# A change to a kernel

A Trainium2 kernel in Tile for eight cores. Each change is traced through the code before it is run; then its result is given, and at the end why.

## The inputs

From the reference program:

~~~python
D_MODEL = 2048
BATCH = 1
SEQ = 256
DEPTH = 2
HEAD_DIM = 128
N_A = DEPTH // 2
N_B = DEPTH - N_A
N_HEADS_A = 12
N_KV_A = 2
HPG_A = N_HEADS_A // N_KV_A
CMP_LEN = 32
CMP_STRIDE = 16
CMP_HIDDEN = 256
SLC_BLK = 64
N_SEL = 16
WIN_A = 512
Q_BLK_A = 64
DIL_CONFIGS = ((128, 1), (512, 4), (2048, 16))
N_DIL_GROUPS = len(DIL_CONFIGS)
DIL_HEADS = 4
N_KV_B = DIL_HEADS
Q_BLK_B = 128
N_MEM = 256
N_MEM_HEADS = 4
D_FF = -(-(8 * D_MODEL) // (3 * 256)) * 256
ROPE_THETA = 10000.0
EPS = 1e-6
NEG_INF = -1e30
TINY = 1e-30
A_Q = N_HEADS_A * HEAD_DIM
A_KV = 6 * N_KV_A * HEAD_DIM
A_GATE = 3 * N_HEADS_A
MEM_Q = N_MEM_HEADS * HEAD_DIM
A_IN = A_Q + A_KV + A_GATE + MEM_Q
A_OUT_IN = A_Q + MEM_Q
B_Q = N_DIL_GROUPS * DIL_HEADS * HEAD_DIM
B_IN = B_Q + MEM_Q
B_OUT_IN = DIL_HEADS * HEAD_DIM + MEM_Q
kernel_name = "yoco_nsa_dilated_mem_swiglu"
~~~

The reference program's inputs, by name, type and shape, before any split over the cores:

~~~text
x: bfloat16 [1, 256, 2048]
mem: bfloat16 [1, 256, 2048]
a_norm_attn: bfloat16 [1, 2048]
a_w_in: bfloat16 [1, 2048, 3620]
a_gate_bias: bfloat16 [1, 36]
a_cmp_pe_k: bfloat16 [1, 32, 128]
a_cmp_w1_k: bfloat16 [1, 4096, 256]
a_cmp_w2_k: bfloat16 [1, 256, 128]
a_cmp_pe_v: bfloat16 [1, 32, 128]
a_cmp_w1_v: bfloat16 [1, 4096, 256]
a_cmp_w2_v: bfloat16 [1, 256, 128]
a_norm_mem: bfloat16 [1, 2048]
a_w_mem_kv: bfloat16 [1, 2048, 1024]
a_w_out: bfloat16 [1, 2048, 2048]
a_norm_ffn: bfloat16 [1, 2048]
a_w_gate: bfloat16 [1, 2048, 5632]
a_w_up: bfloat16 [1, 2048, 5632]
a_w_down: bfloat16 [1, 5632, 2048]
kv_norm: bfloat16 [2048]
w_kv_shared: bfloat16 [2048, 1024]
b_norm_attn: bfloat16 [1, 2048]
b_w_in: bfloat16 [1, 2048, 2048]
b_norm_mem: bfloat16 [1, 2048]
b_w_mem_kv: bfloat16 [1, 2048, 1024]
b_w_out: bfloat16 [1, 1024, 2048]
b_norm_ffn: bfloat16 [1, 2048]
b_w_gate: bfloat16 [1, 2048, 5632]
b_w_up: bfloat16 [1, 2048, 5632]
b_w_down: bfloat16 [1, 5632, 2048]
final_norm: bfloat16 [2048]
~~~

## The kernel

This version passes the check below. Parts that the changes do not touch are left out, as marked.

~~~python
import numpy as np
import ml_dtypes
import concourse.bass as bass
from concourse import mybir
S8 = ("core_a", "core_b", "hbm")
BF = mybir.dt.bfloat16
H = mybir.dt.float16
HS = 1.0 / 16
F32 = mybir.dt.float32
ACT = mybir.ActivationFunctionType
OP = mybir.AluOpType
X = mybir.AxisListType.X
G8 = [list(range(8))]
D = 2048
KT = 16
T = 128
FF = 704
EPS = 1e-6
SCALE = 128 ** -0.5
TINY = 1e-30
NEG = -1e30
def input_shard_spec():
# ... lines 23 to 45 left out
def _consts():
# ... lines 47 to 51 left out
    for c in range(8):
        for h in range(2):
# ... lines 54 to 58 left out
            masks[c, 0:96, (MA0, MA1)[h]:(MA0, MA1)[h] + n] = np.tile(causal, (6, 1))
# ... lines 60 to 62 left out
            masks[c, 0:96, (MC0, MC1)[h]:(MC0, MC1)[h] + nb] = np.tile(cm, (6, 1))
# ... lines 64 to 82 left out
def kernel(tc, ins, outs):
    nc = tc.nc
    out = outs[0]
    V, A, P, PE = nc.vector, nc.scalar, nc.gpsimd, nc.tensor
# ... lines 87 to 94 left out
    with tc.sbuf_pool(name="sb", bufs=1) as sb, tc.sbuf_pool(name="wk", bufs=2) as wk, \
            tc.psum_pool(name="ps", bufs=1) as ps, tc.manual_schedule():
        SY = mybir.DependencyInfo(mybir.DependencyClass.Sync, mybir.DependencyReason.DATA)
        chain = []
        def ld(o, i):
            return nc.sync.dma_start(out=o, in_=i)
        def lds(o, i):
            return nc.scalar.dma_start(out=o, in_=i)
        depths = [3]
        def ldw(o, i):
            depth = depths[0]
            d = nc.sync.dma_start(out=o, in_=i)
            if len(chain) >= depth:
                tc.add_manual_dep(d.ins, chain[-depth].ins.name, SY, reason="paced load")
            chain.append(d)
            return d
        def bank(name, dt=F32):
            return ps.tile([128, 512 if dt == F32 else 1024], dt, name=name, tag="b", bufs=8)
        early2 = sb.tile([128, 2 * KT * FF], BF, name="early2", tag="wgu")
        xin = [early2[:, D * h:D * h + D] for h in range(2)]
        ident = sb.tile([128, 128], BF, name="ident")
        gsrc0 = sb.tile([16, 128], BF, name="gsrc0")
        gsrc = sb.tile([86, 128], BF, name="gsrc")
        cs = sb.tile([128, 2, 256], F32, name="cs")
        fl = sb.tile([128, 6], F32, name="fl")
        gnames = ("a_norm_attn", "a_norm_mem", "kv_norm", "b_norm_attn", "b_norm_mem", "a_norm_ffn", "b_norm_ffn", "final_norm")
        def ld_gain(i):
            n = gnames[i]
            v = ins[n] if n in ("kv_norm", "final_norm") else ins[n][0]
            o = 16 * i if i < 5 else 80 + 2 * (i - 5)
            ld(gsrc[o:o + (16 if i < 5 else 2), :], v.rearrange("(k p) -> k p", p=128))
        ld(xin[0], ins["x"][0, 0:128, :])
        lds(ident[:], id_d[:, :])
# ... lines 128 to 130 left out
        wkt = sb.tile([128, KT, 128], BF, name="wkt")
        ok_ = sp * 128 + ((sp + 2) // 8) * 256 + 1536
        ld(wkt[:], win[:, :, bass.ds(ok_, 128)])
        wv = sb.tile([128, KT, 64], BF, name="wv")
        ov = sp * 64 + (sp // 4) * 256 + 2304
        ld(wv[:], win[:, :, bass.ds(ov, 64)])
        pes = sb.tile([8, 128], BF, name="pes")
# ... lines 138 to 141 left out
        wq = sb.tile([128, KT, 256], BF, name="wq")
# ... lines 143 to 146 left out
        early = sb.tile([128, 6 * D], H, name="early", tag="wdown")
# ... lines 148 to 152 left out
        xo = wk.tile([128, 2, 256], BF, name="xo", tag="qc")
        w1 = sb.tile([128, 2, 4, 256], BF, name="w1")
        w2 = sb.tile([128, 2, 2, 128], BF, name="w2")
        for i, n in enumerate("kv"):
            ldw(w1[:, i], ins[f"a_cmp_w1_{n}"][0].rearrange("(l p) c -> p l c", p=128))
        wg = sb.tile([128, KT, 36], BF, name="wg")
# ... lines 159 to 161 left out
        wmem = [sb.tile([128, KT, 128], BF, name="wmema", tag="wmem"), sb.tile([128, KT, 128], BF, name="wmemb", tag="wkt")]
        def load_wmem(l):
            src = ins["ab"[l] + "_w_mem_kv"][0].rearrange("(k p) c -> p k c", p=128)
            for k in range(0, KT, 4):
                ldw(wmem[l][:, k:k + 4], src[:, k:k + 4])
                if l == 0 and k == 4:
                    ld_gain(6)
                    ld_gain(7)
        def load_wout(l):
            kt = 16 if l == "a" else 8
            t = sb.tile([128, kt, 256], BF, name=f"wout{l}", tag="wq")
            src = ins[f"{l}_w_out"][0].rearrange("(k p) c -> p k c", p=128)
            for k in range(0, kt, 4):
                ldw(t[:, k:k + 4], src[:, k:k + 4])
            return t
        GU = {}
        gu_off = {"X": 0, "G0": 384, "U0": 640, "G1": 896, "U1": 1152}
        def new_gu():
            t = sb.tile([128, 2 * KT * FF], BF, name="wgu", tag="wgu")
            for n, o in gu_off.items():
                c = 384 if n == "X" else 256
                GU[n] = t[:, KT * o:KT * (o + c)].rearrange("p (k c) -> p k c", k=KT)
        def gu_tile(mt, k):
            n, i = {0: ("G0", 0), 1: ("G0", 1), 2: ("G1", 0), 3: ("G1", 1), 4: ("X", 0), 5: ("X", 1), 6: ("X", 2),
                    7: ("U0", 0), 8: ("U0", 1), 9: ("U1", 0), 10: ("U1", 1)}[mt]
            return GU[n][:, k, 128 * i:128 * i + 128]
        def load_gu(l, *names):
            gs = ins[f"{l}_w_gate"][0].rearrange("(k p) c -> p k c", p=128)
            us = ins[f"{l}_w_up"][0].rearrange("(k p) c -> p k c", p=128)
            for n in names:
                parts = {"X": ((0, gs, 512, 192), (192, us, 0, 192)), "G0": ((0, gs, 0, 256),), "G1": ((0, gs, 256, 256),),
                         "U0": ((0, us, 192, 256),), "U1": ((0, us, 448, 256),)}[n]
                for k in range(0, KT, 4):
                    for o, src, c, w in parts:
                        ldw(GU[n][:, k:k + 4, o:o + w], src[:, k:k + 4, c:c + w])
        def load_dn(l):
            wdt = sb.tile([128, 6, D], BF, name=f"wdown{l}", tag="wdown")
            ds_ = ins[f"{l}_w_down"][0]
            for k in range(5):
                for j in range(2):
                    ldw(wdt[:, k, 1024 * j:1024 * j + 1024], ds_[128 * k:128 * k + 128, 1024 * j:1024 * j + 1024])
            ldw(wdt[0:64, 5, :], ds_[640:704, :])
            return wdt
        load_wmem(0)
        gb = sb.tile([1, 36], BF, name="gb")
        ld(gb[:], ins["a_gate_bias"][:, :])
        hm = sb.tile([96, 6], F32, name="hm")
        ld(hm[:], hm_d[:, :])
        masks = sb.tile([128, MEND], BF, name="masks")
# ... lines 211 to 219 left out
        identh = sb.tile([128, 128], H, name="identh")
        V.tensor_copy(identh[:], ident[:])
        ones_r = sb.tile([1, 128], BF, name="ones_r")
        V.memset(ones_r[:], 1.0)
        ones_c = sb.tile([128, 1], BF, name="ones_c")
        V.memset(ones_c[:], 1.0)
        mhalf = sb.tile([128, 1], F32, name="mhalf")
        V.memset(mhalf[:], -0.5)
        onesf = sb.tile([128, 128], F32, name="onesf")
        V.memset(onesf[:], 1.0)
        exp6 = sb.tile([32, 2, 96], F32, name="exp6")
# ... lines 231 to 233 left out
        def warm(n):
            p = bank("warm")
            for _ in range(n):
                PE.matmul(p[:, 0:512], lhsT=ident[:], rhs=ident[:].unsqueeze(1).to_broadcast([128, 4, 128]), start=True, stop=True)
        qpadb = [sb.tile([128, 16, 32], H, name=f"qpadb{h}") for h in range(2)]
# ... lines 239 to 241 left out
        g_at = sb.tile([128, 16], F32, name="g_at")
        def g_at_rows():
            tp = bank("tpg", BF)
            PE.transpose(tp[:, 0:16], gsrc0[:], ident[0:16, 0:16])
            V.tensor_copy(g_at[:], tp[:, 0:16])
        gains = sb.tile([128, 86], F32, name="gains")
        def gain_rows():
            tp = bank("tpg", BF)
            PE.transpose(tp[:, 0:86], gsrc[:], ident[0:86, 0:86])
            V.tensor_copy(gains[:], tp[:, 0:86])
        _, g_mem, g_kv, g_b, g_memb = (gains[:, 16 * i:16 * i + 16] for i in range(5))
        g_ffa, g_ffb, g_fin = (gains[:, 80 + 2 * i:82 + 2 * i] for i in range(3))
        def rope_base(i, h):
            t = wk.tile([128, 2, 128], F32, name="rt", tag="rt", bufs=4)
            tok = slice(128 * h, 128 * h + 128)
            P.tensor_scalar(out=t[:, 0], in0=cs[:, 0, tok], scalar1=fl[:, 2 * i:2 * i + 1], scalar2=fl[:, 2 * i + 1:2 * i + 2],
                            op0=OP.mult, op1=OP.add)
            P.tensor_scalar(out=t[:, 1], in0=cs[:, 1, tok], scalar1=fl[:, 2 * i:2 * i + 1], scalar2=None, op0=OP.mult)
            return t
        def rope_scale(t, rb):
            V.tensor_tensor(out=t[:], in0=t[:], in1=rb.unsqueeze(1).to_broadcast([128, 2, 128]), op=OP.mult)
        def bcast_col(col, dst):
            dgf = wk.tile([128, 128], F32, name="dgf", tag="rb", bufs=1)
            V.tensor_scalar(out=dgf[:], in0=ident[:], scalar1=col, scalar2=None, op0=OP.mult)
            p = bank("rbp")
            PE.matmul(p[:, 0:128], lhsT=onesf[:], rhs=dgf[:], start=True, stop=True)
            V.tensor_copy(dst, p[:, 0:128])
        xT = sb.tile([128, KT, 256], H, name="xT", tag="xT")
        xlo = early[:, 0:4096].rearrange("p (k t) -> p k t", k=KT)
        sqj = early[:, 4096:6144]
        mT0 = sb.tile([128, KT, 128], H, name="mT0", tag="h2_all1")
        mT1 = [sb.tile([128, 8, 128], H, name=f"mT1{j}", tag=f"dn{j}_all1") for j in range(2)]
        def mT(h, j):
            return mT0[:, 8 * j:8 * j + 8] if h == 0 else mT1[j][:]
        ctile = early[:, 6144:8192].bitcast(F32).rearrange("p (a t) -> p a t", a=4)
        hT = [sb.tile([128, 2, T], F32, name=f"hT{h}") for h in range(2)]
        rxb, rxc, xb, rta = {}, {}, {}, {}
        def prep_x(h):
            tok = slice(128 * h, 128 * h + 128)
            ss = wk.tile([128, 4], F32, name="ssx")
            if h == 0:
                V.scalar_tensor_tensor(out=sqj.rearrange("p (k t) -> p k t", k=KT), in0=xin[h].rearrange("p (k t) -> p k t", k=KT), scalar=1.0,
                                       in1=xin[h].rearrange("p (k t) -> p k t", k=KT), op0=OP.mult, op1=OP.mult, accum_out=ss[:, 0:1])
            banks = []
            for j in range(2):
                tpx = bank("tpx", BF).rearrange("p (k t) -> p k t", k=8)
                for k in range(8):
                    PE.transpose(tpx[:, k], xin[h][:, 128 * (8 * j + k):128 * (8 * j + k) + 128], ident[:])
                banks.append(tpx)
            if h == 0:
                g_at_rows()
            for k in range(KT):
                A.activation(out=xT[:, k, tok], in_=banks[k // 8][:, k % 8], func=ACT.Copy, scale=g_at[:, k:k + 1])
            xb[h] = (banks, ss)
        def prep_sq(h):
            A.activation(out=sqj.rearrange("p (k t) -> p k t", k=KT), in_=xin[h].rearrange("p (k t) -> p k t", k=KT), func=ACT.Square, accum_out=xb[h][1][:, 0:1])
        def prep_lo(h, k0, k1):
            tok = slice(128 * h, 128 * h + 128)
            for k in range(k0, k1):
                V.scalar_tensor_tensor(out=xlo[:, k, tok], in0=xb[h][0][k // 8][:, k % 8], scalar=g_at[:, k:k + 1], in1=xT[:, k, tok], op0=OP.mult, op1=OP.subtract)
        def prep_r1(h):
            ss = xb[h][1]
            rc_ = sb.tile([128, 1], F32, name=f"rxc{h}")
            V.tensor_scalar(out=ss[:, 1:2], in0=ss[:, 0:1], scalar1=1.0 / D, scalar2=EPS, op0=OP.mult, op1=OP.add)
            P.tensor_tensor(out=rc_[:], in0=ss[:, 1:2], in1=mhalf[:], op=OP.pow)
            rxc[h] = rc_
        def prep_r2(h):
            rb_ = wk.tile([128, 128], F32, name=f"rxb{h}", tag=f"r{h}", bufs=1)
            bcast_col(rxc[h][:], rb_[:])
            rxb[h] = rb_
            for t in rta[h]:
                rope_scale(t, rxb[h][:])
        def blend(pst, n, dst):
            tb = wk.tile([128, 256], H, name="blt", tag="blt", bufs=1)
            A.activation(out=tb[:, 0:n * 128], in_=pst, func=ACT.Copy)
            tq = bank("tpb", H)
            for i in range(n):
                PE.transpose(tq[:, 128 * i:128 * i + 128], tb[:, 128 * i:128 * i + 128], identh[:])
            V.tensor_scalar(out=dst, in0=tq[:, 0:n * 128], scalar1=fl[:, 5:6], scalar2=None, op0=OP.mult)
            V.scalar_tensor_tensor(out=dst, in0=tb[:, 0:n * 128], scalar=fl[:, 4:5], in1=dst, op0=OP.mult, op1=OP.add)
        def fold(t, g, dve=KT):
            for k in range(KT):
                if k < dve:
                    A.activation(out=t[:, k].bitcast(H), in_=t[:, k], func=ACT.Copy, scale=g[:, k:k + 1])
                else:
                    V.tensor_scalar(out=t[:, k].bitcast(H), in0=t[:, k], scalar1=g[:, k:k + 1], scalar2=None, op0=OP.mult)
                yield
        mshs = {}
        def mem_norm_a(h):
            tok = slice(128 * h, 128 * h + 128)
            src = memin[h]
            ss = wk.tile([128, 2], F32, name="ss")
            A.activation(out=sqj.rearrange("p (k t) -> p k t", k=KT), in_=src.rearrange("p (k t) -> p k t", k=KT), func=ACT.Square, accum_out=ss[:, 0:1])
            mshs[h] = ss
        def mem_norm_r(h):
            ss = mshs[h]
            V.tensor_scalar(out=ss[:, 1:2], in0=ss[:, 0:1], scalar1=1.0 / D, scalar2=EPS, op0=OP.mult, op1=OP.add)
            P.tensor_tensor(out=ss[:, 1:2], in0=ss[:, 1:2], in1=mhalf[:], op=OP.pow)
        def mem_norm_b(h):
            sh = memin[h].bitcast(H)
            V.tensor_scalar(out=sh, in0=memin[h], scalar1=mshs[h][:, 1:2], scalar2=None, op0=OP.mult)
        def mem_norm_c(h):
            tok = slice(128 * h, 128 * h + 128)
            sh = memin[h].bitcast(H)
            for j in range(2):
                tpx = bank("tph", H).rearrange("p (k t) -> p k t", k=8)
                for k in range(8):
                    PE.transpose(tpx[:, k], sh[:, 128 * (8 * j + k):128 * (8 * j + k) + 128], identh[:])
                A.activation(out=mT(h, j), in_=tpx, func=ACT.Copy)
        def mem_mm(l):
            p = bank("mkv")
            for k in range(KT):
                for h in range(2):
                    PE.matmul(p[:, 128 * h:128 * h + 128], lhsT=wmem[l][:, k].bitcast(H), rhs=mT(h, k // 8)[:, k % 8], start=(k == 0 and h == 0), stop=(k == KT - 1 and h == 1))
            return p
        def mem_kv(l, dst):
            blend(mem_mm(l)[:, 0:256], 2, dst)
        def rope(pst, n, tab):
            a = wk.tile([128, 2, 128], F32, name="ra", tag="ra")
            b = wk.tile([128, 2, 128], F32, name="rb", tag="rb", bufs=1)
            p3 = pst.rearrange("p (i t) -> p i t", i=n)
            co, si = (tab[:, j].unsqueeze(1).to_broadcast([128, n, 128]) for j in range(2))
            V.tensor_tensor(out=b[0:64, 0:n], in0=p3[64:128], in1=si[64:128], op=OP.mult)
            V.tensor_tensor(out=b[64:128, 0:n], in0=p3[0:64], in1=si[0:64], op=OP.mult)
            V.tensor_tensor(out=a[:, 0:n], in0=p3, in1=co, op=OP.mult)
            return a, b
        def bcast(cc, sem, o, i, **kw):
            inc = cc.remote_dma_broadcast_einops(o, i, remote_sem=sem, **kw)
            cc.wait_inc(sem, inc, acquire=[o])
        class Stat:
            def __init__(self, ssall, name):
                self.ss, self.name = ssall, name
            def a(self):
                p = bank("str")
                PE.matmul(p[:, 0:1], lhsT=self.ss, rhs=ones8[:, 0:1], start=True, stop=True)
                rc = wk.tile([128, 2], F32, name="rcs", tag="rc")
                V.tensor_scalar(out=rc[:, 0:1], in0=p[:, 0:1], scalar1=HS * HS / D, scalar2=HS * HS * EPS, op0=OP.mult, op1=OP.add)
                P.tensor_tensor(out=rc[:, 1:2], in0=rc[:, 0:1], in1=mhalf[:], op=OP.pow)
                self.dgf = wk.tile([128, 512], H, name="dgf", tag="xq", bufs=1)[:].bitcast(F32)[:, 0:128]
                V.tensor_scalar(out=self.dgf, in0=ident[:], scalar1=rc[:, 1:2], scalar2=None, op0=OP.mult)
            def b(self):
                self.r = wk.tile([128, 128], F32, name=self.name, tag="r" + self.name[-1], bufs=1)
                p = bank("rbp")
                PE.matmul(p[:, 0:128], lhsT=onesf[:], rhs=self.dgf, start=True, stop=True)
                V.tensor_copy(self.r[:], p[:, 0:128])
        def xtile(l, n, h, shape, dt=H):
            return sb.tile(shape, dt, name=f"{n}_all{l}{h}", tag=f"{n}_all{h}")
        def send_h(cc, sems, h, gain, dst, ssdst):
            hsrc = hT[h]
            hb = wk.tile([128, 2, T], H, name="hb", tag="hb", bufs=1)
            sqt = wk.tile([128, 2, T], BF, name="sqt", tag="sqt", bufs=1)
            if gain is None:
                V.tensor_scalar(out=hb[:], in0=hsrc[:], scalar1=HS, scalar2=None, op0=OP.mult)
            else:
                for f in range(2):
                    V.tensor_scalar(out=hb[:, f], in0=hsrc[:, f], scalar1=gain[:, f:f + 1], scalar2=HS, op0=OP.mult, op1=OP.mult)
            A.activation(out=sqt[:], in_=hsrc[:], func=ACT.Square)
            bcast(cc, sems[0], dst, hb[:], repeat="R p f t -> S p R f t")
            def sums():
                p = bank("sts")
                for f in range(2):
                    PE.matmul(p[0:1, 0:T], lhsT=ones_c[:], rhs=sqt[:, f], start=(f == 0), stop=(f == 1))
                s1 = wk.tile([1, T], F32, name="s1", tag="s1", bufs=1)
                A.activation(out=s1[:], in_=p[0:1, 0:T], func=ACT.Copy)
                bcast(cc, sems[1], ssdst, s1[:], repeat="R p f -> S (R p) f")
            return sums
        def out_proj(h, o, w, nh):
            p = bank("op")
            for f in range(2):
                for k in range(nh):
                    PE.matmul(p[:, 128 * f:128 * f + 128], lhsT=w[:, k, 128 * f:128 * f + 128], rhs=o[:, :, k, :], start=(k == 0), stop=(k == nh - 1))
            V.tensor_tensor(out=hT[h][:], in0=hT[h][:], in1=p[:, 0:256].rearrange("p (f t) -> p f t", f=2), op=OP.add)
        acts = {}
        def gu_gen(h, rhs, stat):
            act = wk.tile([128, 6, T], H, name="act", tag="act")
            acts[h] = act
            bk = {}
            slots = {5: "U0", 6: "U1", 7: "U2", 8: "U3", 0: "G0", 1: "G1", 2: "G2", 3: "G3", 9: "W0", 4: "W2", 10: "Z0"}
            def mm(mt):
                n, i = slots[mt]
                if n not in bk:
                    bk[n] = bank("gu" + n).rearrange("p (i t) -> p i t", i=4)
                o = bk[n][:, int(i)]
                for k in range(KT):
                    PE.matmul(o, lhsT=gu_tile(mt, k), rhs=rhs[:, k // 2, k % 2], start=(k == 0), stop=(k == KT - 1))
            lo, hi, al = slice(0, 64), slice(64, 128), slice(0, 128)
            def mulr(o, i, sl, n, dst, f32):
                rb = stat.r[sl].unsqueeze(1).to_broadcast([sl.stop - sl.start, n, 128])
                if f32:
                    V.tensor_tensor(out=o[dst], in0=i, in1=rb, op=OP.mult)
                else:
                    V.scalar_tensor_tensor(out=o[dst], in0=i, scalar=0.5 * HS, in1=rb, op0=OP.mult, op1=OP.mult)
            def gate(parts):
                gr = wk.tile([128, 2, T], F32, name="gr", tag="gr", bufs=2)
                for o, i, sl, n in parts:
                    mulr(gr[:, o:o + n], i, sl, n, sl, True)
                if len(parts) == 2:
                    V.tensor_scalar(out=gr[hi, 1], in0=stat.r[hi], scalar1=0.0, scalar2=None, op0=OP.mult)
                th = wk.tile([128, 2, T], F32, name="th", tag="th", bufs=1)
                A.activation(out=th[:], in_=gr[:], func=ACT.Tanh, scale=0.5)
                return gr, th
            def silu(out, g):
                V.scalar_tensor_tensor(out=out, in0=g[1][:], scalar=1.0, in1=g[0][:], op0=OP.add, op1=OP.mult)
            def new_ur():
                return wk.tile([128, 2, T], H, name="ur", tag="ur", bufs=1)
            mm(5)
            yield
            stat.a()
            mm(6)
            yield
            mm(4)
            yield
            stat.b()
            mm(0)
            yield
            mm(1)
            G, U, W = bk["G"], bk["U"], bk["W"]
            g0 = gate([(0, G[:, 0:2], al, 2)])
            yield
            mm(7)
            silu(g0[0][:], g0)
            g2 = gate([(0, W[:, 2:3], al, 1), (1, U[lo, 0:1], lo, 1)])
            yield
            mm(8)
            ur = new_ur()
            mulr(ur, U[hi, 0:2], hi, 2, lo, False)
            mulr(ur, U[lo, 1:3], lo, 2, hi, False)
            V.tensor_tensor(out=act[:, 0:2], in0=g0[0][:], in1=ur[:], op=OP.mult)
            silu(act[:, 4:6], g2)
            yield
            mm(2)
            yield
            mm(3)
            g1 = gate([(0, G[:, 2:4], al, 2)])
            ur = new_ur()
            mulr(ur, U[hi, 2:4], hi, 2, lo, False)
            mulr(ur[:, 0:1], U[lo, 3:4], lo, 1, hi, False)
            silu(g1[0][:], g1)
            yield
            mm(9)
            mulr(ur[:, 1:2], W[lo, 0:1], lo, 1, hi, False)
            V.tensor_tensor(out=act[:, 2:4], in0=g1[0][:], in1=ur[:], op=OP.mult)
            ur = new_ur()
            mulr(ur[:, 0:1], W[hi, 0:1], hi, 1, lo, False)
            yield
            mm(10)
            Z = bk["Z"]
            mulr(ur[:, 0:1], Z[lo, 0:1], lo, 1, hi, False)
            mulr(ur[:, 1:2], Z[hi, 0:1], hi, 1, lo, False)
            V.tensor_tensor(out=act[:, 4], in0=act[:, 4], in1=ur[:, 0], op=OP.mult)
            V.tensor_tensor(out=act[lo, 5], in0=act[lo, 5], in1=ur[lo, 1], op=OP.mult)
            yield
        def dn_gen(cc, dn, sems, h, wdt):
            act = acts[h]
            for f in range(2):
                part = wk.tile([128, 8, T], H, name="part", tag="part")
                for s4 in range(2):
                    p = bank("dn")
                    for ks in (range(4), (4,), (5,)):
                        for i in range(4):
                            c0 = 256 * (4 * s4 + i) + 128 * f
                            for k in ks:
                                kk = 128 if k < 5 else 64
                                PE.matmul(p[:, 128 * i:128 * i + 128], lhsT=wdt[0:kk, k, c0:c0 + 128], rhs=act[0:kk, k],
                                          start=(k == 0 and i == 0), stop=(k == 5 and i == 3))
                    o = part[:, 4 * s4:4 * s4 + 4].rearrange("p a t -> p (a t)")
                    if s4 == 0:
                        A.activation(out=o, in_=p[:], func=ACT.Copy)
                    else:
                        V.tensor_copy(o, p[:])
                        bcast(cc, sems[f], dn[f], part[:], rearrange="R p S t -> S p R t")
                    yield
        def dn_fin(dn, h):
            p = bank("df")
            for f in range(2):
                for rr in range(8):
                    PE.matmul(p[:, 128 * f:128 * f + 128], lhsT=identh[:], rhs=dn[f][:, rr], start=(rr == 0), stop=(rr == 7))
            V.scalar_tensor_tensor(out=hT[h][:], in0=p[:, 0:256].rearrange("p (f t) -> p f t", f=2), scalar=1.0 / HS, in1=hT[h][:], op0=OP.mult, op1=OP.add)
        def mem_attn(qpads, kvm, osend, nh0):
# ... lines 521 to 525 left out
            st = wk.tile([128, 4], F32, name="stm", tag="stm")
            V.reduce_max(out=st[:, 0:1], in_=sc[:, 0:256], axis=X)
            V.tensor_scalar(out=st[:, 1:2], in0=st[:, 0:1], scalar1=-SCALE, scalar2=None, op0=OP.mult)
            pm = wk.tile([128, 256], H, name="pmm", tag="pmm")
# ... lines 530 to 532 left out
            dg = wk.tile([128, 128], H, name="dgm", tag="dgm")
# ... lines 534 to 538 left out
            pts = wk.tile([128, 2, 128], H, name="ptsm", tag="ptsm")
# ... lines 540 to 560 left out
        ba["mem"] = sb.tile([128, 8, 256], H, name="mem_alla", tag="mem_all")
        def run(g):
            for _ in g:
                pass
        hsil = sb.tile([128, 2, 2, 2, NB], H, name="hsil")
        pe = sb.tile([128, 8], F32, name="pe")
        mss = [sb.tile([128, 256], H, name=f"ms{l}") for l in range(2)]
        gates = sb.tile([96, 2, 2, 3], F32, name="gates")
        with tc.collective(replica_groups=G8, shared_outs=[t[:] for t in ba.values()], sems=19) as cc:
# ... lines 570 to 578 left out
            def kv_mm(h):
                tok = slice(128 * h, 128 * h + 128)
                p = bank("kvp")
                for i, xx in enumerate((xT, xlo)):
                    for k in range(KT):
                        PE.matmul(p[:, 0:128], lhsT=wkt[:, k], rhs=xx[:, k, tok], start=(k == 0 and i == 0), stop=(k == KT - 1 and i == 1))
                for k in range(KT):
                    PE.matmul(p[:, 128:192], lhsT=xT[:, k, tok], rhs=wv[:, k], start=(k == 0), stop=(k == KT - 1))
                pkv[h] = p
            def kv_ev(h):
                p = pkv[h]
                kvs = wk.tile([128, 2, 128], H, name="kvs", tag="kvs")
                vs = wk.tile([128, 64], H, name="vs", tag="vs")
                a, b = rope(p[:, 0:128], 1, rta[h][0])
                V.tensor_tensor(out=a[:, 0], in0=a[:, 0], in1=b[:, 0], op=OP.add)
                A.activation(out=kvs[:, 0], in_=a[:, 0], func=ACT.Copy)
                A.activation(out=vs[:], in_=p[:, 128:192], func=ACT.Copy, scale=rxc[h][:])
                yield
                V.tensor_tensor(out=kvs[:, 1], in0=a[:, 0], in1=kvs[:, 0], op=OP.subtract)
                bcast(cc, next(sem), ba["kv", h][:], kvs[:], repeat="R p w f -> S p R w f")
                bcast(cc, next(sem), ba["v", h][:], vs[:], repeat="R p f -> S p R f")
            pqa = {}
            def q_mm(h, heads=(0, 1)):
                tok = slice(128 * h, 128 * h + 128)
                if 0 in heads:
                    pqa[h] = bank("qp")
                p = pqa[h]
                for i in heads:
                    for j, xx in enumerate((xT, xlo)):
                        for k in range(KT):
                            PE.matmul(p[:, 128 * i:128 * i + 128], lhsT=wq[:, k, 128 * i:128 * i + 128], rhs=xx[:, k, tok], start=(k == 0 and j == 0), stop=(k == KT - 1 and j == 1))
            def q_ev(h):
                p = pqa[h]
                qs = wk.tile([128, 8, 2, 2, 16], H, name="qs", tag="qs")
                a, b = rope(p[:, 0:256], 2, rta[h][1])
                V.tensor_tensor(out=a[:], in0=a[:], in1=b[:], op=OP.add)
                a4 = a[:].rearrange("p i (s t) -> p i s t", s=8)
                qv = qs[:].rearrange("p s w i t -> p w i s t")
                A.activation(out=qv[:, 0], in_=a4, func=ACT.Copy)
                yield
                V.tensor_tensor(out=qv[:, 1], in0=a4, in1=qv[:, 0], op=OP.subtract)
                bcast(cc, next(sem), ba["q", h][:], qs[:].rearrange("p s w i t -> p s (w i) t"), rearrange="R p S i t -> S p R i t")
            def gate_mm():
                xq = wk.tile([128, KT, 32], H, name="xq", tag="xq", bufs=1)
                for h in range(2):
                    V.tensor_tensor(out=xq[:, :, 16 * h:16 * h + 16], in0=xT[:, :, bass.ds(vp * 16 + 128 * h, 16)],
                                    in1=rxb[h][:, bass.ds(vp * 16, 16)].unsqueeze(1).to_broadcast([128, KT, 16]), op=OP.mult)
                p = bank("gps")
                for k in range(KT):
                    PE.matmul(p[0:32, 0:36], lhsT=xq[:, k], rhs=wg[:, k], start=(k == 0), stop=False)
                PE.matmul(p[0:32, 0:36], lhsT=ones_r[0:1, 0:32], rhs=gb[:], start=False, stop=True)
                g16 = wk.tile([32, 36], F32, name="g16", tag="g16", bufs=1)
                V.tensor_copy(g16[:], p[0:32, 0:36])
                return g16
            def gate_ev(g16):
                p = bank("gps2")
                for h in range(2):
                    PE.matmul(p[0:96, 36 * h:36 * h + 36], lhsT=exp6[:, h], rhs=g16[:], start=True, stop=True)
                gm = wk.tile([96, 4, 6, 3], F32, name="gm", tag="gm", bufs=1)
                V.tensor_tensor(out=gm[:], in0=p[0:96, 0:72].rearrange("p (g h b) -> p g h b", g=4, h=6),
                                in1=hm[:].unsqueeze(1).unsqueeze(3).to_broadcast([96, 4, 6, 3]), op=OP.mult)
                gt = gates[:].rearrange("p h g b -> p (h g) b")
                V.reduce_sum(out=gt, in_=gm[:].rearrange("p g h b -> p g b h"), axis=X)
                A.activation(out=gt, in_=gt, func=ACT.Tanh, scale=0.5)
                V.tensor_scalar(out=gt, in0=gt, scalar1=1.0, scalar2=0.5, op0=OP.add, op1=OP.mult)
            def comp_hid(h):
                kv = ba["kv", h]
                nb, b0 = (7, 0) if h == 0 else (8, 7)
                V.tensor_tensor(out=ctile[:, :, 128 * h:128 * h + 128], in0=kv[:, 0:4, 0], in1=kv[:, 0:4, 1], op=OP.add)
                xs = wk.tile([128, 4, 4, 8], H, name="xs", tag="xs", bufs=1)
# ... lines 649 to 660 left out
                hs = wk.tile([128, 64], H, name="hs", tag="hs", bufs=1)
# ... lines 662 to 665 left out
            def attn_a(h):
# ... lines 667 to 670 left out
                qc = wk.tile([128, 2, 16, 16], H, name="qc", tag="qc")
                for w in range(2):
                    V.tensor_copy(qc[:, w].rearrange("p (r i) t -> p r (i t)", i=2), qa[:, :, 2 * w:2 * w + 2].rearrange("p r i t -> p r (i t)"))
                    V.tensor_copy(qpad[h][:, w, :, 0:16], qc[:, w, 12:16])
                nb, b0 = (7, 0) if h == 0 else (8, 7)
                nblk = NB0 if h == 0 else NB
                kvt = [ba["kv", i] for i in range(nk)]
                moff = (MA0, MA1)[h]
# ... lines 679 to 681 left out
                for g in range(2):
                    sc = bank("sca")
                    PE.matmul(sc[0:96, 0:2 * n], lhsT=ident[0:96, 0:96], rhs=masks[0:96, moff:moff + n].unsqueeze(1).to_broadcast([96, 2, n]), start=True, stop=False)
                    for br in range(2):
                        for kt in range(nk):
                            o = br * n + kt * 128
                            for a_, b_ in ((0, 0), (0, 1), (1, 0)):
                                PE.matmul(sc[0:96, o:o + 128], lhsT=ql[g][a_], rhs=kvt[kt][:, 4 + 2 * br + g, b_], start=False, stop=(br == 1 and kt == nk - 1 and a_ == 1))
                    scs.append(sc)
                yield
                st = wk.tile([96, 24], F32, name="sta", tag="sta")
# ... lines 693 to 697 left out
                th = wk.tile([128, 64], F32, name="thc", tag="thc", bufs=1)
# ... lines 699 to 711 left out
                kc = wk.tile([128, 2, 16], H, name="kc", tag="kc")
                vc = wk.tile([16, 256], H, name="vc", tag="vc")
# ... lines 714 to 725 left out
                prt = wk.tile([96, 2, 2, 256], H, name="pr", tag="prt")
                pc = wk.tile([96, 2, 16], H, name="pc", tag="pc")
# ... lines 728 to 740 left out
                for g in range(2):
                    dg = wk.tile([96, 3, 96], H, name="dg", tag="dg")
# ... lines 743 to 750 left out
                    pq = wk.tile([128, 4, 96], H, name="pts", tag="pts")
# ... lines 752 to 754 left out
                pcs = wk.tile([16, 192], H, name="pcs", tag="pcs", bufs=1)
# ... lines 756 to 767 left out
            osa = [sb.tile([128, 16, 16], H, name=f"osend{h}") for h in range(2)]
            def attn_a_mem(h):
                yield from mem_attn([qpad[h][:, 0], qpad[h][:, 1]], ba["mem"], osa[h], 12)
            def steps(g, n):
                for _ in range(n):
                    next(g)
            def weave(main, side, every):
                for i, _ in enumerate(main):
                    if i % every == every - 1:
                        next(side, None)
# ... lines 778 to 782 left out
            prep_lo(1, 4, 5)
            run(e)
            q_mm(0)
            prep_sq(1)
# ... lines 787 to 792 left out
            prep_r2(1)
            run(e)
            mem_norm_a(1)
            mem_norm_r(0)
# ... lines 797 to 799 left out
            mem_norm_b(0)
            run(e)
            gain_rows()
            tp = bank("tpp", BF)
# ... lines 804 to 806 left out
            mem_norm_r(1)
            fm = fold(wmem[0], g_mem, 7)
            steps(fm, 4)
            mem_norm_c(0)
            comp_hid(0)
            a0, a1, m0, m1 = attn_a(0), attn_a(1), attn_a_mem(0), attn_a_mem(1)
            next(a0)
            warm(8)
            steps(fm, 3)
            e = q_ev(1)
            next(e)
            mem_norm_b(1)
            run(e)
            mem_norm_c(1)
            steps(fm, 9)
            g16 = gate_mm()
            gate_ev(g16)
            pm = mem_mm(0)
            comp_hid(1)
            next(a0)
            blend(pm[:, 0:256], 2, mss[0][:])
            bcast(cc, next(sem), ba["mem"][:], mss[0][:], repeat="R p f -> S p R f")
            next(a0)
            next(a1)
            next(a0)
            next(m0)
            next(m0)
            next(a1)
            next(a0)
            next(m0)
            for h in range(2):
                tpx = bank("tpx", BF).rearrange("p (k t) -> p k t", k=8)
                for f in range(2):
                    PE.transpose(tpx[:, f], xo[:, h, 128 * f:128 * f + 128], ident[:])
                V.tensor_copy(hT[h][:], tpx[:, 0:2])
            run(a0)
            next(m0)
            run(m0)
            bcast(cc, next(sem), ba["o", 0][:], osa[0][:], repeat="R p n t -> S p R n t")
            next(a1)
            warm(6)
            rtb = [(rope_base(2, h), rope_base(0, h)) for h in range(2)]
            wdna = load_dn("a")
            ld(masks[:, MB0:], mk_d[bass.ds(sp, 1)].rearrange("a p f -> p (a f)")[:, MB0:])
            winb = sb.tile([128, KT, 256], BF, name="winb", tag="xT")
            for k in range(0, KT, 4):
                ldw(winb[:, k:k + 4], ins["b_w_in"][0].rearrange("(k p) c -> p k c", p=128)[:, k:k + 4])
            wkvb = sb.tile([128, KT, 128], BF, name="wkvb", tag="wkt")
            for k in range(0, KT, 4):
                ldw(wkvb[:, k:k + 4], ins["w_kv_shared"].rearrange("(k p) c -> p k c", p=128)[:, k:k + 4])
            next(m1)
            out_proj(0, ba["o", 0], wouta, 16)
            fs = send_h(cc, [next(sem), next(sem)], 0, g_ffa, ba["hg", 0][:], ba["ss", 0][:])
            fs()
            next(a1)
            next(m1)
            sA = [Stat(ba["ss", h][:], f"rA{h}") for h in range(2)]
            G = gu_gen(0, ba["hg", 0], sA[0])
            steps(G, 1)
            next(a1)
            next(m1)
            steps(G, 1)
            run(a1)
            next(m1)
            steps(G, 1)
            run(m1)
            bcast(cc, next(sem), ba["o", 1][:], osa[1][:], repeat="R p n t -> S p R n t")
            steps(G, 4)
            out_proj(1, ba["o", 1], wouta, 16)
            fs = send_h(cc, [next(sem), next(sem)], 1, g_ffa, ba["hg", 1][:], ba["ss", 1][:])
            next(G)
            fs()
            fm = fold(wmem[1], g_memb, 8)
            fq = fold(winb, g_b, 8)
            for _ in G:
                for f in (fm, fm, fm, fm, fq, fq):
                    next(f, None)
            run(fm)
            mem_kv(1, mss[1][:])
            woutb = load_wout("b")
            dna = [ba["dn", 0, f] for f in range(2)]
            fk = fold(wkvb, g_kv, 8)
            for _ in dn_gen(cc, [t[:] for t in dna], [next(sem), next(sem)], 0, wdna):
                for f in (fq, fq, fk, fk, fk):
                    next(f, None)
            G = gu_gen(1, ba["hg", 1], sA[1])
            for _ in range(3):
                next(G)
                next(fk, None)
            dn_fin(dna, 0)
            fs = send_h(cc, [next(sem), next(sem)], 0, None, ba["h2", 0][:], ba["ss2", 0][:])
            run(fq)
            run(fk)
            load_gu("b", "X")
            next(G)
            fs()
            steps(G, 2)
            load_gu("b", "G0")
        bb = {}
        for f in range(2):
            bb["dna", f] = xtile("a", f"dn{f}", 1, [128, 8, T])
        bb["h2a"] = xtile("a", "h2", 1, [128, 8, 2, T])
        bb["ss2a"] = xtile("a", "ss2", 1, [8, T], F32)
        bb["o"] = sb.tile([128, 2, 8, 8, 16], H, name="o_allb", tag="w1")
        for h in range(2):
            bb["q", h] = xtile("b", "q", h, [128, 8, 2, 16])
            bb["kv", h] = sb.tile([128, 8, 128], H, name=f"kv_allb{h}", tag=f"dn{h}_all0")
            bb["hg", h] = sb.tile([128, 8, 2, T], H, name=f"hg_allb{h}", tag=f"o_all{h}")
            bb["ss", h] = sb.tile([8, T], F32, name=f"ss_allb{h}", tag=f"ss_all{h}")
            bb["dn", h] = sb.tile([128, 2, 8, T], H, name=f"dn_allb{h}", tag=f"kv_all{h}")
            bb["h2", h] = sb.tile([128, 8, 2, T], H, name=f"h2_allb{h}", tag=("hg_all0", "h2_all0")[h])
            bb["ss2", h] = sb.tile([8, T], F32, name=f"ss2_allb{h}", tag=("ss2_all0", "ss2_b1")[h])
        bb["mem"] = sb.tile([128, 8, 256], H, name="mem_allb", tag="mem_all")
        sB = [Stat(ba["ss2", 0][:], "rB0"), Stat(bb["ss2a"][:], "rB1")]
        h2a = [ba["h2", 0], bb["h2a"]]
        pk, pq = {}, {}
        def mm_k(h):
            hin = h2a[h]
            pk[h] = bank("kvb")
            for k in range(KT):
                PE.matmul(pk[h][:, 0:128], lhsT=wkvb[:, k].bitcast(H), rhs=hin[:, k // 2, k % 2], start=(k == 0), stop=(k == KT - 1))
        def mm_q(h):
            hin = h2a[h]
            pq[h] = bank("qb")
            for i in range(2):
                for k in range(KT):
                    PE.matmul(pq[h][:, 128 * i:128 * i + 128], lhsT=winb[:, k, 128 * i:128 * i + 128].bitcast(H), rhs=hin[:, k // 2, k % 2], start=(k == 0), stop=(k == KT - 1))
        def ev_k(h):
            tk = rtb[h][0]
            rope_scale(tk, sB[h].r[:])
            a, b = rope(pk[h][:, 0:128], 1, tk)
            V.tensor_tensor(out=a[:, 0], in0=a[:, 0], in1=b[:, 0], op=OP.add)
            kvs = wk.tile([128, 128], H, name="kvsb", tag="kvs")
            blend(a[:, 0], 1, kvs[:])
            bcast(cc, next(sem), bb["kv", h][:], kvs[:], repeat="R p f -> S p R f")
        def ev_q(h):
            tq = rtb[h][1]
            rope_scale(tq, sB[h].r[:])
            qs = wk.tile([128, 8, 2, 16], H, name="qs", tag="qs")
            a, b = rope(pq[h][:, 0:256], 2, tq)
            V.tensor_tensor(out=qs[:].rearrange("p s i t -> p i s t"), in0=a[:].rearrange("p i (s t) -> p i s t", s=8),
                            in1=b[:].rearrange("p i (s t) -> p i s t", s=8), op=OP.add)
            bcast(cc, next(sem), bb["q", h][:], qs[:], rearrange="R p S i t -> S p R i t")
        def attn_b(h):
# ... lines 951 to 954 left out
            os_ = sb.tile([128, 8, 16], H, name=f"osendb{h}")
# ... lines 956 to 958 left out
            st = wk.tile([128, 16], F32, name="stb", tag="stb")
# ... lines 960 to 974 left out
            pr = wk.tile([128, 3, 256], H, name="prb", tag="prt")
# ... lines 976 to 981 left out
            dg = wk.tile([128, 128], H, name="dgm", tag="dgm")
# ... lines 983 to 989 left out
            pts = wk.tile([128, 2, 128], H, name="ptsm", tag="ptsm")
            A.activation(out=pts[:].rearrange("p a b -> p (a b)")[:, 0:n], in_=pt[:, 0:n], func=ACT.Copy)
            next(ma)
            po = bank("pod")
            for hh in range(4):
                for kt in range(nk):
                    PE.matmul(po[:, 16 * hh:16 * hh + 16], lhsT=kvt[kt][:, 4 + hh, :], rhs=pts[:, kt, 32 * hh:32 * hh + 16], start=(kt == 0), stop=(kt == nk - 1))
            yield
            for _ in ma:
                pass
            V.tensor_copy(os_[:, 0:4, :].rearrange("p a b -> p (a b)"), po[:, 0:64])
            bcast(cc, next(sem), bb["o"][:, h], os_[:], repeat="R p n t -> S p R n t")
        mm_k(0)
        sB[0].a()
        next(G)
        with tc.collective(replica_groups=G8, shared_outs=[t[:] for t in bb.values()], sems=23) as cc:
            sem = iter(cc.sems)
            sB[0].b()
            mm_q(0)
            ev_k(0)
            next(G)
            ev_q(0)
            load_gu("b", "U0")
            next(G)
            bcast(cc, next(sem), bb["mem"][:], mss[1][:], repeat="R p f -> S p R f")
            next(G)
            b0, b1 = attn_b(0), attn_b(1)
            next(b0)
            run(G)
            next(b0)
            load_gu("b", "G1", "U1")
            dnat = [bb["dna", f] for f in range(2)]
            Dn = dn_gen(cc, [t[:] for t in dnat], [next(sem), next(sem)], 1, wdna)
            next(Dn)
            next(b0)
            next(Dn)
            next(b0)
            next(Dn)
            run(b0)
            next(Dn)
            out_proj(0, bb["o"][:, 0], woutb, 8)
            fs = send_h(cc, [next(sem), next(sem)], 0, g_ffb, bb["hg", 0][:], bb["ss", 0][:])
            wdnb = load_dn("b")
            dn_fin(dnat, 1)
            fs()
            fs = send_h(cc, [next(sem), next(sem)], 1, None, bb["h2a"][:], bb["ss2a"][:])
            warm(4)
            fs()
            warm(4)
            sF = [Stat(bb["ss", h][:], f"rA{h}") for h in range(2)]
            G = gu_gen(0, bb["hg", 0], sF[0])
            steps(G, 1)
            mm_k(1)
            sB[1].a()
            next(G)
            sB[1].b()
            mm_q(1)
            ev_k(1)
            next(G)
            ev_q(1)
            next(G)
            next(b1)
            next(G)
            next(b1)
            steps(G, 2)
            next(b1)
            next(G)
            next(b1)
            next(G)
            run(b1)
            run(G)
            out_proj(1, bb["o"][:, 1], woutb, 8)
            fs = send_h(cc, [next(sem), next(sem)], 1, g_ffb, bb["hg", 1][:], bb["ss", 1][:])
            dnb = [[bb["dn", h][:, f] for f in range(2)] for h in range(2)]
            Dn = dn_gen(cc, dnb[0], [next(sem), next(sem)], 0, wdnb)
            next(Dn)
            fs()
            run(Dn)
            G = gu_gen(1, bb["hg", 1], sF[1])
            steps(G, 4)
            dn_fin(dnb[0], 0)
            fs = send_h(cc, [next(sem), next(sem)], 0, g_fin, bb["h2", 0][:], bb["ss2", 0][:])
            next(G)
            fs()
            run(G)
            Dn = dn_gen(cc, dnb[1], [next(sem), next(sem)], 1, wdnb)
            def final(h):
                p = bank("str")
                PE.matmul(p[:, 0:1], lhsT=bb["ss2", h][:], rhs=ones8[:, 0:1], start=True, stop=True)
                rc = wk.tile([128, 2], F32, name="rc", tag="rc")
                V.tensor_scalar(out=rc[:, 0:1], in0=p[:, 0:1], scalar1=HS * HS / D, scalar2=HS * HS * EPS, op0=OP.mult, op1=OP.add)
                P.tensor_tensor(out=rc[:, 1:2], in0=rc[:, 0:1], in1=mhalf[:], op=OP.pow)
                for j in range(2):
                    tpx = bank("tpf", H).rearrange("p (k t) -> p k t", k=8)
                    for k in range(8):
                        kk = 8 * j + k
                        PE.transpose(tpx[:, k], bb["h2", h][:, kk // 2, kk % 2], identh[:])
                    o = wk.tile([128, 1024], BF, name="fo", tag="part")[:]
                    i_ = tpx.rearrange("p a b -> p (a b)")
                    if j == 0:
                        A.activation(out=o, in_=i_, func=ACT.Copy, scale=rc[:, 1:2])
                    else:
                        V.tensor_scalar(out=o, in0=i_, scalar1=rc[:, 1:2], scalar2=None, op0=OP.mult)
                    nc.sync.dma_start(out=out[0, 128 * h:128 * h + 128, 1024 * j:1024 * j + 1024], in_=o)
            steps(Dn, 2)
            final(0)
            run(Dn)
            dn_fin(dnb[1], 1)
            fs = send_h(cc, [next(sem), next(sem)], 1, g_fin, bb["h2", 1][:], bb["ss2", 1][:])
            fs()
            final(1)
~~~

## The check

Each version is built for the chip and then run in the instruction-level simulator with its race detector on. The run must end, and the outputs must be finite and agree with the reference within bounds. A version can fail by a data race, a semaphore race, a deadlock, NaN or inf, wrong values, a read of memory that it has not written, or a refusal by the build. The simulator fills memory that was never written with NaN and refuses most reads of bytes that still belong to an earlier tile. Tile gives a tile its slot at its first write; tiles of one tag take their slots in the order in which the code first writes them, while other ready work may be reordered; a deadlock over slots is found when the kernel is built.

## Change 1, to the kernel above

~~~diff
--- before.py
+++ after.py
@@ -321,7 +321,7 @@
             V.scalar_tensor_tensor(out=dst, in0=tb[:, 0:n * 128], scalar=fl[:, 4:5], in1=dst, op0=OP.mult, op1=OP.add)
         def fold(t, g, dve=KT):
             for k in range(KT):
-                if k < dve:
+                if k < dve or (dve == 0 and k % 2 == 0):
                     A.activation(out=t[:, k].bitcast(H), in_=t[:, k], func=ACT.Copy, scale=g[:, k:k + 1])
                 else:
                     V.tensor_scalar(out=t[:, k].bitcast(H), in0=t[:, k], scalar1=g[:, k:k + 1], scalar2=None, op0=OP.mult)
@@ -377,7 +377,7 @@
                 rc = wk.tile([128, 2], F32, name="rcs", tag="rc")
                 V.tensor_scalar(out=rc[:, 0:1], in0=p[:, 0:1], scalar1=HS * HS / D, scalar2=HS * HS * EPS, op0=OP.mult, op1=OP.add)
                 P.tensor_tensor(out=rc[:, 1:2], in0=rc[:, 0:1], in1=mhalf[:], op=OP.pow)
-                self.dgf = wk.tile([128, 512], H, name="dgf", tag="xq", bufs=1)[:].bitcast(F32)[:, 0:128]
+                self.dgf = (wk.tile([128, 128], F32, name="dgf", tag="rb", bufs=1)[:] if self.name[1] == "B" else wk.tile([128, 512], H, name="dgf", tag="xq", bufs=1)[:].bitcast(F32)[:, 0:128])
                 V.tensor_scalar(out=self.dgf, in0=ident[:], scalar1=rc[:, 1:2], scalar2=None, op0=OP.mult)
             def b(self):
                 self.r = wk.tile([128, 128], F32, name=self.name, tag="r" + self.name[-1], bufs=1)
@@ -460,9 +460,9 @@
             yield
             mm(7)
             silu(g0[0][:], g0)
+            yield
+            mm(8)
             g2 = gate([(0, W[:, 2:3], al, 1), (1, U[lo, 0:1], lo, 1)])
-            yield
-            mm(8)
             ur = new_ur()
             mulr(ur, U[hi, 0:2], hi, 2, lo, False)
             mulr(ur, U[lo, 1:3], lo, 2, hi, False)
@@ -862,30 +862,33 @@
             next(m1)
             sA = [Stat(ba["ss", h][:], f"rA{h}") for h in range(2)]
             G = gu_gen(0, ba["hg", 0], sA[0])
-            steps(G, 1)
+            fm = fold(wmem[1], g_memb, 0)
+            fq = fold(winb, g_b, 0)
+            def gstep(n, *fs_):
+                for _ in range(n):
+                    next(G)
+                    for f in fs_:
+                        next(f, None)
+            gstep(1, fm)
             next(a1)
             next(m1)
-            steps(G, 1)
+            gstep(1, fm)
             run(a1)
             next(m1)
-            steps(G, 1)
+            gstep(1, fm, fm)
             run(m1)
             bcast(cc, next(sem), ba["o", 1][:], osa[1][:], repeat="R p n t -> S p R n t")
-            steps(G, 4)
+            gstep(4, fm, fm, fm)
             out_proj(1, ba["o", 1], wouta, 16)
             fs = send_h(cc, [next(sem), next(sem)], 1, g_ffa, ba["hg", 1][:], ba["ss", 1][:])
-            next(G)
+            run(fm)
+            gstep(1, fq, fq)
             fs()
-            fm = fold(wmem[1], g_memb, 8)
-            fq = fold(winb, g_b, 8)
-            for _ in G:
-                for f in (fm, fm, fm, fm, fq, fq):
-                    next(f, None)
-            run(fm)
+            gstep(3, fq, fq, fq)
             mem_kv(1, mss[1][:])
             woutb = load_wout("b")
             dna = [ba["dn", 0, f] for f in range(2)]
-            fk = fold(wkvb, g_kv, 8)
+            fk = fold(wkvb, g_kv, 0)
             for _ in dn_gen(cc, [t[:] for t in dna], [next(sem), next(sem)], 0, wdna):
                 for f in (fq, fq, fk, fk, fk):
                     next(f, None)
@@ -1038,7 +1041,7 @@
             warm(4)
             sF = [Stat(bb["ss", h][:], f"rA{h}") for h in range(2)]
             G = gu_gen(0, bb["hg", 0], sF[0])
-            steps(G, 1)
+            steps(G, 2)
             mm_k(1)
             sB[1].a()
             next(G)
@@ -1049,13 +1052,12 @@
             ev_q(1)
             next(G)
             next(b1)
-            next(G)
             next(b1)
-            steps(G, 2)
+            steps(G, 1)
             next(b1)
-            next(G)
+            steps(G, 1)
             next(b1)
-            next(G)
+            steps(G, 1)
             run(b1)
             run(G)
             out_proj(1, bb["o"][:, 1], woutb, 8)
~~~

### Trace

1. The diff in order.
 - `fold`: with `dve == 0`, even k goes to `A.activation` and odd k to `V.tensor_scalar`. It touches the weight tile, in place.
 - `Stat.a`: for names whose second letter is "B", `dgf` comes from tag "rb" (wk, bufs=1) instead of "xq".
 - `gu_gen`: `g2 = gate(...)` moves behind a yield and behind `mm(8)`. It touches tags "gr" and "th" and banks U and W.
 - Layer a: `fm` and `fq` are created earlier and advanced through `gstep`; the loop over G becomes `gstep(3, fq, fq, fq)`; `fk` gets `dve` 0.
 - Layer b: `steps(G, 2)` before `mm_k(1)`; the interleaving of G with `b1` shifts.

2. `fold`. For k=0 the condition `k < 0 or (0 == 0 and 0 % 2 == 0)` is true, so A; k=1 goes to V; k=14 to A; k=15 to V. `fold(wmem[0], g_mem, 7)` has `dve` 7, so its second clause is false and it is unchanged. Both forms read `t[:, k]` as BF and write `.bitcast(H)` over the same 2-byte elements, with a float32 `[128,1]` scale. Operands are in SBUF, and each engine already ran that form. Do A and V collide? Each k is its own slice, 128 or 256 columns wide, so the writes are disjoint. The matmul in `mem_mm` reads them through the same tile, so the dependency is tracked. Closed.

3. How many folds run before each reader?
 - `fm`: `gstep(1, fm)` gives 1, the second gives 2, `gstep(1, fm, fm)` gives 4, and `gstep(4, fm, fm, fm)` adds 12 for 16. `run(fm)` exhausts it. `mem_kv(1, ...)`, its reader, follows.
 - `fq`: 2, then 3*3 for 11. `dn_gen` yields four times (f = 0, 1 by s4 = 0, 1) with two each, which completes 16, and `run(fq)` stays. The reader is `mm_q(0)`, later.
 - `fk`: 12 in `dn_gen`, 3 more beside G, then `run(fk)`. The reader is `mm_k(0)`, later.
 No slice is folded twice, since each name is one generator.

4. Can a fold now block A or V on a load that itself waits for later A or V work? `wmem[1]` has tag "wkt", and `wkvb` has the same tag with bufs=1. Tiles of one tag are first written in code order, and `wkvb` is loaded before the first `fm`, so the load of `wmem[1]` stands before `wkvb` on the sync queue, in unprinted lines. Its own slot frees after `kv_mm` has read `wkt`. The loads of `wkvb` wait for `mem_mm(1)`, and nothing `fm` or `fq` needs is behind them: `winb` is queued in front of `wkvb`.

5. `winb` uses tag "xT", whose printed last readers are the projections and `gate_mm`, all ahead of the first `fq`. In front of it stands `wdna`, in the slot of `early`; its printed uses (`xlo`, `sqj`, `ctile`) come from the prologue and `comp_hid`, both called before `next(a0)` resumes. Some lines of `comp_hid` and `attn_a` are not printed; `a1` is run to its end before the first `fq` in any case. `fk` starts after `mem_kv(1)`, so the wait of `wkvb` on `mem_mm(1)` can be met. The gains are written by `gain_rows`, far earlier. No cycle appears.

6. The count of G steps in layer a. `gu_gen` has 11 yields; the moved one keeps 11 (after mm 5, 6, 4, 0, 1, 7, 8, 2, 3, 9, 10). `gstep` takes 1+1+1+4+1+3 = 11, so `mm(10)` and the products into `act[:, 4]` and `act[lo, 5]` are emitted before `dn_gen` reads `acts[0]`. Only the return after the last yield stays unexecuted, and it holds no instruction. A bare `next(G)` inside `gstep` never meets StopIteration.

7. The moved `g2`. It reads `W[:, 2:3]` (mt 4 in W2) and `U[lo, 0:1]` (mt 5), both written in steps 1 to 3. `mm(8)` writes U3, other columns of bank U, before the read; its `start=True` clears written-bits of the bank, not data, and U0 to U2 are finished sums by then. In the old order the later `mulr` calls read U after `mm(8)` just so. Does "th" with one slot jam? g0's `th` is last read by `silu(g0[0][:], g0)`, one step before g2's activation writes the new one. "gr" has two slots: g0's is read by the product into `act[:, 0:2]`, g2's by `silu(act[:, 4:6], g2)`, both before g1's `gate`. The names W, U and `al` are bound in step 5.

8. `dgf` in tag "rb". The other tiles there are `bcast_col`'s `[128,128]` and `rope`'s b `[128,2,128]`, so the slot is 1024 B and the 512 B tile fits without growth. Is a rope tile first written between `a()` and `b()`? For sB[0]: `sB[0].a()`, `next(G)`, `sB[0].b()`; G has no "rb" tile, and `ev_k(0)` comes after `b()`. For sB[1]: `sB[1].a()`, `next(G)` (now `mm(4)`), `sB[1].b()`, `mm_q(1)`, `ev_k(1)`. So `rope` in `ev_k` waits only for the matmul of `b()`, earlier in code. The older "rb" tile in front of sB[1] is the b of `ev_q(0)`, fully read. `self.name` is set in `__init__`; "rB0"[1] and "rB1"[1] are "B", and "rA0" keeps "xq".

9. Layer b with `steps(G, 2)`. Step 2 runs `sF[0].a()` and fills an "xq" dgf; `sB[1].a()` uses "rb", so both live at once. `sF[0].b()` falls in step 4, after `ev_k(1)`. It writes tag "r0", whose rB0 was last read by `ev_q(0)`. `sB[1].r` takes "r1" from sA[1], whose G was run out. The "rc" column is consumed within `a()`.

10. The count in layer b: 2, 3, 4, 5, then b1 twice, 6, b1, 7, b1, 8, `run(b1)`, `run(G)`. `b1` advances as often as before (four, then run). At the first `next(b1)` the old order held U, W and G as well, so attn_b's share of the eight banks is no smaller. Its interior is partly left out, but its calls keep their order.

11. Broadcasts keep their order: `next(sem)` is called in the same sequence in both collectives, since neither `gstep` nor `steps` draws one.

12. Weighing. No fault is found. The riskiest new access is the early fold of `wmem[1]` on A and V while `wkvb` already queues for the slot; `run(fm)` followed by `mem_kv(1, mss[1][:])` closes it, with no needed load behind `wkvb`. The "rb" sharing is closed by `sB[1].b()` standing before `ev_k(1)`. The remaining doubt is in the unprinted lines and in bank timing. The forecast is a pass.

Verdict before the run: it passes the check (chance of passing: 88 in 100).

### Result

The version passed the check.

## Why change 1 passed

A near version deadlocked:

~~~text
concourse.bass_interp.DeadlockException: Deadlock detected!
Tile dgf_2467 (needed by I-2468, InstTensorScalarPtr from kernel.py::381) is waiting for a slot of tag 'xq' of pool 'wk' (bufs=1); all of that tag's slots are held by dgf_2427.
If the tiles on a line above must be live at the same time, raise bufs= for their tag or give some of them another tag.
Core 0, ins I-2488, InstMatmult from kernel.py::385 deadlocked waiting for instruction I-2468, InstTensorScalarPtr from kernel.py::381 to complete in instruction I-2488
Core 0, ins I-2489, InstTensorCopy from kernel.py::386 deadlocked waiting for instruction I-2488, InstMatmult from kernel.py::385 to complete in instruction I-2489
[cut]
~~~

From that version to this one:

~~~diff
--- before.py
+++ after.py
@@ -378,5 +378,5 @@
                 V.tensor_scalar(out=rc[:, 0:1], in0=p[:, 0:1], scalar1=HS * HS / D, scalar2=HS * HS * EPS, op0=OP.mult, op1=OP.add)
                 P.tensor_tensor(out=rc[:, 1:2], in0=rc[:, 0:1], in1=mhalf[:], op=OP.pow)
-                self.dgf = wk.tile([128, 512], H, name="dgf", tag="xq", bufs=1)[:].bitcast(F32)[:, 0:128]
+                self.dgf = (wk.tile([128, 128], F32, name="dgf", tag="rb", bufs=1)[:] if self.name[1] == "B" else wk.tile([128, 512], H, name="dgf", tag="xq", bufs=1)[:].bitcast(F32)[:, 0:128])
                 V.tensor_scalar(out=self.dgf, in0=ident[:], scalar1=rc[:, 1:2], scalar2=None, op0=OP.mult)
             def b(self):
~~~

The place most easily broken is the pair of live `dgf` tiles in layer b. `steps(G, 2)` now runs `sF[0].a()`, which writes a `dgf` in the one-slot tag 'xq'. Its only reader is the matmul of `sF[0].b()`, and that comes with the fourth `next(G)`, after `ev_k(1)`. Between them the code issues `sB[1].a()` and `sB[1].b()`.

With both in 'xq', `sB[1].a()` waits for a slot that frees only after a matmul standing behind `sB[1].b()` on the tensor engine. The Trainium skill's TensorE page says matmuls start and complete in program order.

The near version shows this. `dgf_2467`, "needed by I-2468", waits for 'xq' (`bufs=1`), held by `dgf_2427`, and the matmul I-2488 waits for I-2468. The message names no object, but by the code `dgf_2427` is sF[0]'s and `dgf_2467` is sB[1]'s: no other two `Stat` tiles would stand in 'xq' with their readers reversed.

The rule, from the message and the code: under `tc.manual_schedule()`, a one-slot tag cannot hold a second tile whose reader precedes the first tile's reader on one engine. `tag="rb"` for names with `self.name[1] == "B"` separates them. No 'rb' tile is written between `sB[1].a()` and `sB[1].b()`, and `rope` in `ev_k(1)` follows.

Before the change, `steps(G, 1)` put `sF[0].a()` after `sB[1].a()`, so the slot's readers came in order.

On a chip. No chip run of this version is shown, and a pass in the simulator leaves that open.

The trace in hindsight. The forecast was right. Step 9 decided it: `sF[0].a()` fills 'xq' in G's second step, `sB[1].a()` uses "rb", and `sF[0].b()` comes only in G's fourth step. Step 8 closed the "rb" side. Neither said that one shared slot would have deadlocked, and step 12 ranked the early fold of `wmem[1]` as riskier.

Step 7 is false in one detail: "The names W, U and `al` are bound in step 5". `al` is bound before `mm(5)`, in the first step; only W and U (with G) are bound in the fifth.

The counts recompute: 11 yields; 16 and 11 folds.

Steps 4, 5 and 10 rested partly on left-out lines. The pass settles that no cycle arose there.

To carry over. When generator steps are moved so that two `Stat` objects have both run `a()` before either runs `b()`, check that their `dgf` tiles do not share a one-slot tag with the first tile's reader placed behind the second's on the tensor engine.
